# A change to a kernel

A Trainium2 kernel in Tile. Each change is traced through the code before it is run; then its result is given, and at the end why.

## The inputs

From the reference program:

~~~python
D_MODEL = 1024
BATCH = 1
SEQ = 512
DEPTH = 2
N_MIXERS = 2
N_POOL_LAYERS = (DEPTH + 1) // 2
N_ATTN_LAYERS = DEPTH // 2
ALPHA = (2.0 * DEPTH) ** 0.25
BETA = (8.0 * DEPTH) ** -0.25
LN_EPS = 1e-5
POOL_WINDOWS = (2, 4, 8, 16)
N_GROUPS = len(POOL_WINDOWS)
GROUP_W = D_MODEL // N_GROUPS
HEAD_DIM = 64
N_HEADS = D_MODEL // (2 * HEAD_DIM)
V_DIM = 2 * HEAD_DIM
D_ATTN = N_HEADS * V_DIM
Q_BLOCK = 128
NUM_BUCKETS = 32
MAX_EXACT = NUM_BUCKETS // 2
MAX_DISTANCE = 128
D_FF = ((int(math.ceil(8 * D_MODEL / 3)) + 255) // 256) * 256
kernel_name = "hybrid_pool_diffattn_deepnorm"
_drawn_inputs = setup_inputs
def setup_inputs(seed: int = 0) -> dict:
    key = jax.random.key(seed)
    ks = jax.random.split(key, 20)
    f32 = jnp.float32
    nrm = lambda k, s: jax.random.normal(k, s, f32)
    x = nrm(ks[0], (BATCH, SEQ, D_MODEL))
    pool_w = nrm(ks[1], (N_POOL_LAYERS, N_GROUPS, GROUP_W, GROUP_W)) * (GROUP_W ** -0.5) * BETA
    pool_scale = 1.0 + 0.02 * nrm(ks[2], (N_POOL_LAYERS, D_MODEL))
    w_qk = nrm(ks[3], (N_ATTN_LAYERS, D_MODEL, 2 * D_ATTN)) * (D_MODEL ** -0.5)
    w_v = nrm(ks[4], (N_ATTN_LAYERS, D_MODEL, D_ATTN)) * (D_MODEL ** -0.5) * BETA
    w_qkv = jnp.concatenate([w_qk, w_v], axis=-1)
    w_o = nrm(ks[5], (N_ATTN_LAYERS, D_ATTN, D_MODEL)) * (D_ATTN ** -0.5) * BETA
    lam_p = 0.1 * nrm(ks[6], (N_ATTN_LAYERS, 4, HEAD_DIM))
    subln_g = 1.0 + 0.02 * nrm(ks[7], (N_ATTN_LAYERS, V_DIM))
    rel_table = 0.5 * nrm(ks[8], (NUM_BUCKETS, N_HEADS))
    w_gate = nrm(ks[9], (DEPTH, D_MODEL, D_FF)) * (D_MODEL ** -0.5) * BETA
    w_up = nrm(ks[10], (DEPTH, D_MODEL, D_FF)) * (D_MODEL ** -0.5) * BETA
    w_down = nrm(ks[11], (DEPTH, D_FF, D_MODEL)) * (D_FF ** -0.5) * BETA
    ln_mix_g = 1.0 + 0.02 * nrm(ks[12], (DEPTH, D_MODEL))
    ln_mix_b = 0.02 * nrm(ks[13], (DEPTH, D_MODEL))
    ln_ffn_g = 1.0 + 0.02 * nrm(ks[14], (DEPTH, D_MODEL))
    ln_ffn_b = 0.02 * nrm(ks[15], (DEPTH, D_MODEL))
    return {"x": x, "pool_w": pool_w, "pool_scale": pool_scale, "w_qkv": w_qkv, "w_o": w_o,
            "lam_p": lam_p, "subln_g": subln_g, "rel_table": rel_table, "w_gate": w_gate,
            "w_up": w_up, "w_down": w_down, "ln_mix_g": ln_mix_g, "ln_mix_b": ln_mix_b,
            "ln_ffn_g": ln_ffn_g, "ln_ffn_b": ln_ffn_b}
def setup_inputs(seed=0):
    import zlib
    import numpy as np
    out = dict(_drawn_inputs(seed))
    spreads = {}
    factors = {'pool_scale': 8.0, 'subln_g': 8.0}
    for name, (base, spread) in spreads.items():
        noise = np.random.default_rng([zlib.crc32(name.encode()), seed]).standard_normal(out[name].shape)
        drawn = base * np.exp(spread * noise) if base else spread * noise
        out[name] = __import__('jax').numpy.asarray(drawn.astype(out[name].dtype))
    for name, factor in factors.items():
        out[name] = (out[name] * factor).astype(out[name].dtype)
    return out
~~~

## The kernel

This version passes the check below. Parts that the changes do not touch are left out, as marked.

~~~python
import math
from contextlib import ExitStack
import ml_dtypes
import numpy as np
import concourse.bass as bass
import concourse.tile as tile
from concourse import mybir
from concourse._compat import with_exitstack
from concourse.masks import make_identity
F32 = mybir.dt.float32
F32R = mybir.dt.float32r
BF16 = mybir.dt.bfloat16
# ... lines 13 to 15 left out
S = 512
# ... lines 17 to 20 left out
SB = S // P
FB = FF // P
HEADS = 8
# ... lines 24 to 41 left out
RAWS = 5
HALF = FB // 2
DOWN = ("P1", "Q5", "P6", "Q3", "P7", "P2", "Q4")
# ... lines 45 to 50 left out
ORDER = "f0 f1 f2 f3 p3 f4 p4 f5 p5 p6 p7 p8 p9 p10".split()
# ... lines 52 to 56 left out
AFFINE = {("P6", 2): (0, 1), ("P6", 3): (1, 1), ("Q3", 1): (2, 0), ("Q3", 2): (3, 0)}
GATE = ("P1", "Q5", "P6", "Q3", "P7", "P2", "Q4")
BEGUN = ("P6", "Q5", "P7", "Q3", "Q4")
BY_DMA = (0, 3, 4, 5)
PAIRS = [(0, 2), (2, 2), (4, 2), (6, 2), (8, 2), (10, 1)]
@with_exitstack
def trunk(ctx, tc, x, wall, pscale, lam_p, subln, table, lng, lnb, band, first, onehot, out):
    nc = tc.nc
    keep = ctx.enter_context(tc.tile_pool(name="keep", bufs=1))
    ps = ctx.enter_context(tc.tile_pool(name="ps", bufs=8, space=bass.MemoryType.PSUM))
    dram = ctx.enter_context(tc.tile_pool(name="dram", bufs=1, space=bass.MemoryType.DRAM))
    def bank(name):
        return ps.tile([P, 512], F32, tag="bank", name=name)
    xt = keep.tile([P, 2, 2, KB, 256], F32R, name="xt")
    def region(name):
        return keep.tile([P, 8192], F32R, tag="region", name=name)
    pooled = region("pooled").rearrange("p (i k t) -> p i k t", i=2, k=KB)
    ph, pl = pooled[:, 0], pooled[:, 1]
    def weight_pair(name):
        return tuple(
            keep.tile([P, 1024], F32R, tag=f"w{q}", name=f"{name}{q}", bufs=WBUFS) for q in "hl"
        )
    first_pair = weight_pair("pw0")
    res = keep.tile([P, SB, D], F32, name="res")
    def load_x(s):
        for d in range(2):
            c = slice(d * 512, (d + 1) * 512)
            nc.sync.dma_start(out=res[:, s, c], in_=x[s * P : (s + 1) * P, c])
    parts = {}
# ... lines 86 to 91 stand in the diff
    def rows_of_ffn(layer, c):
        g = list(range(c, c + 2 * EARLY[layer]))
        g += [c + 4 * k + i for k in PRE for i in (0, 3)]
        for kind, i in units(layer):
            g += [c + 2 * i + j for j in range(2)] if kind == "f" else [c + 4 * i + j for j in range(4)]
        return g + list(range(c + 2 * FB, c + 3 * FB))
    order_of_rows = (
        [vrow[0], vrow[0] + 1, vrow[3], vrow[3] + 1, qrow, qrow + 1, vrow[0], vrow[0] + 1]
        + [qrow + 2, qrow + 3, vrow[2], vrow[2] + 1]
        + list(range(qrow + 4, qrow + 2 * HEADS))
    )
    rows_of_wall = [0, 1] + rows_of_ffn(0, 2)
    attn = len(rows_of_wall)
    mixw = qrow + 2 * HEADS
    rows_of_wall += order_of_rows
    last_rows = len(rows_of_wall)
    rows_of_wall += [mixw + r for r in (4, 2, 3, 5, 6, 7)]
    rows_of_wall += rows_of_ffn(1, qrow + 3 * HEADS)
    total = len(rows_of_wall)
    added = {attn + 6 + r: vrow[1] + r for r in range(2)}
    added.update({last_rows + 1 + r: mixw + 6 + r for r in range(2)})
    by_dma = {attn + c for c in (9, *range(12, 24))}
    by_dma |= {last_rows + c for c in BY_DMA}
    def fetch(upto):
        while fetched[0] < min(upto, total):
            c = fetched[0]
            raws[c] = keep.tile([P, 1024], F32, tag="raw", name=f"raw{c}", bufs=RAWS)
            nc.sync.dma_start(out=raws[c], in_=wall[rows_of_wall[c]])
            if c in added:
                nc.gpsimd.dma_start(out=raws[c], in_=wall[added[c]], accum_op=ALU.add)
            fetched[0] += 1
    def split(dst_h, dst_l, src, scale=1.0, low=None):
        if scale != 1.0:
            nc.scalar.mul(dst_h, src, scale)
            nc.vector.scalar_tensor_tensor(
                dst_l, src, scale, dst_h.bitcast(F32), op0=ALU.mult, op1=ALU.subtract
            )
        else:
            nc.scalar.copy(dst_h, src)
            (low or nc.vector).tensor_tensor(dst_l, src, dst_h.bitcast(F32), op=ALU.subtract)
# ... lines 132 to 138 stand in the diff
                nc.scalar.copy(h, raw)
                nc.scalar.mul(l, raw, -1.0)
                nc.gpsimd.dma_start(
                    out=l, in_=wall[rows_of_wall[c]].bitcast(F32R), accum_op=ALU.add
                )
            else:
                split(h, l, raw, low=low)
            parts[c] = (h, l)
            divided[0] += 1
    def weights(c):
        ready(c + 1)
        return parts[c]
    def mm3(acc, a, b, start, stop):
        (ah, al), (bh, bl) = a, b
        nc.tensor.matmul(acc, ah, bh, start=start, stop=False)
        nc.tensor.matmul(acc, ah, bl, start=False, stop=False)
        nc.tensor.matmul(acc, al, bh, start=False, stop=stop)
    ident = keep.tile([P, P], F32, name="ident")
    make_identity(nc, ident)
    mhalf = keep.tile([P, 1], F32, name="mhalf")
    nc.gpsimd.memset(mhalf, -0.5)
    eps_t = keep.tile([P, 1], F32, name="eps_t")
    nc.gpsimd.memset(eps_t, EPS)
# ... lines 162 to 176 left out
    def residual(s, d, acc, scale=ALPHA):
        z = res[:, s, d * 512 : (d + 1) * 512]
        nc.vector.scalar_tensor_tensor(z, z, scale, acc, op0=ALU.mult, op1=ALU.add)
# ... lines 180 to 185 left out
    def spread_of(n, s):
        mv = keep.tile([P, 2], F32, tag="mv", name=f"mv{n}_{s}", bufs=2)
        nc.vector.bn_aggr(mv, stats.pop((n, s)))
        rs = keep.tile([P, 1], F32, tag="rs", name=f"rs{n}_{s}", bufs=2)
        nc.vector.tensor_scalar(rs, mv[:, 1:2], scalar1=EPS, scalar2=None, op0=ALU.add)
        nc.gpsimd.tensor_tensor(rs, rs, mhalf, op=ALU.pow)
        scales[n, s] = (mv, rs)
    def norm(n, s, done=None):
        if (n, s) not in scales:
            spread_of(n, s)
        mv, rs = scales.pop((n, s))
        z = res[:, s, :]
        if not done:
            nc.vector.tensor_scalar(
                z, z, scalar1=mv[:, 0:1], scalar2=rs, op0=ALU.subtract, op1=ALU.mult
# ... lines 201 to 203 left out
        halves = [slice(d * 512, (d + 1) * 512) for d in range(2)]
        for c in halves:
            nc.vector.scalar_tensor_tensor(
                z[:, c], z[:, c], mv[:, 0:1], gb[:, 0, c], op0=ALU.subtract, op1=ALU.mult
            )
        for c in halves:
            nc.vector.scalar_tensor_tensor(
                z[:, c], z[:, c], rs, gb[:, 1, c], op0=ALU.mult, op1=ALU.add
            )
            done(s, c)
    def affine(n, s, d=None):
# ... lines 215 to 217 left out
        nc.vector.tensor_tensor(z, z, gb[:, 0, c], op=ALU.mult)
        nc.vector.tensor_tensor(z, z, gb[:, 1, c], op=ALU.add)
    turns = {}
    def transposed(n, s):
        turns[n, s] = [bank(f"pt{n}_{s}_{i}") for i in range(2)]
        for kk in range(KB):
            nc.tensor.transpose(
                turns[n, s][kk // 4][:, kk % 4 * P : (kk % 4 + 1) * P],
                res[:, s, kk * P : (kk + 1) * P],
                ident,
            )
    def turned(n, s, kept=None):
        for i, pt in enumerate(turns.pop((n, s))):
# ... lines 231 to 244 left out
            split(*(xt[:, s // 2, j, 4 * i : 4 * i + 4, o : o + P] for j in range(2)), y)
    def turned_apart(n, s):
# ... lines 247 to 257 left out
        def in_full(i):
            for k in range(4):
                a, bias, scale = affine_of(i, k)
                nc.vector.tensor_scalar(
                    ys[i][:, k, :], a, scalar1=scale, scalar2=bias, op0=ALU.mult, op1=ALU.add
# ... lines 263 to 269 left out
        for i in (1, 0):
            nc.vector.tensor_tensor(ls[i], ys[i], hs[i].bitcast(F32), op=ALU.subtract)
# ... lines 272 to 278 left out
    def tall_step(step):
# ... lines 280 to 282 left out
        else:
            nc.gpsimd.dma_start(out=talls[0], in_=two_rows(step), accum_op=ALU.add)
    lines = dram.tile([HEADS, LINE], F32, name="lines")
    ctx.enter_context(tc.manual_schedule())
    with tc.tile_pool(name="pool", bufs=1) as pp:
# ... lines 288 to 291 left out
        nc.scalar.dma_start(out=d0, in_=first)
# ... lines 293 to 295 left out
        fetch(1)
        load_x(2)
        fetch(2)
        load_x(3)
        fetch(3)
# ... lines 301 to 314 left out
        xnh, xnl = (
            xt[:, i].rearrange("p a k s -> p (a k s)").rearrange("p (s d) -> p s d", s=SB)
            for i in range(2)
        )
        def split_x(s, d, low=None):
            c = slice(d * 512, (d + 1) * 512)
            split(xnh[:, s, c], xnl[:, s, c], res[:, s, c], low=low)
# ... lines 322 to 325 left out
        warm = bank("warm")
# ... lines 327 to 331 left out
        split(fh[:16, :, 0:16], fl[:16, :, 0:16], d0)
        split_x(0, 1)
        split(sch, scl, scrow)
# ... lines 335 to 338 left out
        def scale_weights(c):
            raw = raws[c]
            for j in range(2):
                r = raw[:, j * 512 : (j + 1) * 512].rearrange("p (k e) -> p k e", k=2)
                nc.vector.tensor_tensor(
# ... lines 344 to 346 left out
                    op=ALU.mult,
                )
        def pool_weights(c):
            h, l = weight_pair(f"pw{c}") if c else first_pair
            split(h, l, raws.pop(c))
# ... lines 352 to 356 left out
        made = {(0, g): bank(f"pool0_{g}") for g in range(4)}
        def spread():
            for c in range(2):
                scb.append(bank(f"sc{c}"))
# ... lines 361 to 383 left out
        def split_pooled(half, *groups):
            for g in groups:
                c = slice(half * 256, (half + 1) * 256)
                split(
# ... lines 388 to 392 left out
        def mixed(s, *ds):
            if s not in mixes:
                mixes[s] = [bank(f"mix{s}_{d}") for d in range(2)]
# ... lines 396 to 418 left out
        for g in range(4):
            made[1, g] = bank(f"pool1_{g}")
# ... lines 421 to 445 left out
        line = pp.tile([HEADS, LINE], F32, name="line")
        far = pp.tile([HEADS, 1], F32, name="far")
        nc.gpsimd.memset(line[:, NEAR:], 0.0)
        split(tbh, tbl, tb)
# ... lines 450 to 453 left out
        lines_bank = bank("lines")
# ... lines 455 to 483 left out
    def ffn(layer, late):
# ... lines 485 to 490 left out
        tt = nc.vector.tensor_tensor
        with tc.tile_pool(name=f"ffn{layer}", bufs=1) as fp:
# ... lines 493 to 505 left out
            def fetch_item(j):
                p, i = items[j]
                w = 512 * PAIRS[i][1]
                t = keep.tile([P, 1024], F32, tag="raw", name=f"r{layer}_{j}", bufs=RAWS)[:, :w]
                src = {"P1": 0, "P2": 2, "Q3": 3}
                if p in src:
                    nc.sync.dma_start(out=t, in_=block(i, src[p]))
                else:
                    m = {"Q5": 0, "P6": 3, "P7": 1, "Q4": 2}[p]
                    nc.sync.dma_start(out=t, in_=tsum[m, i, :, :w])
                drops[j] = t
            def refill():
                while held[0] < RAWS:
                    if fetched[0] < c1:
                        fetch(fetched[0] + 1)
# ... lines 521 to 544 left out
            def pair_chunks(k):
# ... lines 546 to 562 left out
                for w in order_of.split(", "):
# ... lines 564 to 576 left out
            halves = {j: parts[c0 + j] for j in range(divided[0] - c0)}
            finished = set(halves)
# ... lines 579 to 581 left out
            def advance(upto, strict=False):
                upto = min(upto, len(chunks))
                while not all(j in finished for j in range(upto)):
# ... lines 585 to 588 left out
                    if kind == "sum":
                        tt(t, raws[pair[0]], raws[pair[1]], op=ALU.add)
                    elif kind == "cast":
                        halves[j] = weight_pair(f"g{layer}_{j}")
                        nc.scalar.copy(halves[j][0], t)
                    else:
                        h, l = halves[j]
                        tt(l, t, h.bitcast(F32), op=ALU.subtract)
                        finished.add(j)
# ... lines 598 to 605 left out
            def product(acc, j, lo, hi, apart=None):
                h, l = halves[j]
                if apart:
                    for i, (w, e, ks) in enumerate(apart):
                        for k in ks:
                            nc.tensor.matmul(
                                wide(acc, lo, hi), (h, l)[w][:, k * P : (k + 1) * P],
                                x_at(k, lo, hi)[e], start=i == 0 and k == ks[0],
                                stop=i == len(apart) - 1 and k == ks[-1],
                            )
                    return
                for k in range(KB):
                    mm3(
                        wide(acc, lo, hi),
                        (h[:, k * P : (k + 1) * P], l[:, k * P : (k + 1) * P]),
                        x_at(k, lo, hi),
                        k == 0,
                        k == KB - 1,
                    )
            def gated(f, pg, pu):
                sg = keep.tile([P, S], F32, tag="y", name=f"sg{layer}_{f}", bufs=2)
                nc.scalar.activation(sg, pg, AF.Silu)
                tt(hid[:, f, :], sg, pu, op=ALU.mult)
# ... lines 629 to 633 left out
            def sums_of_x():
                r0, r1 = second_half
                r2, r3 = spare(5), spare(16)
                def whole(t, a, b):
                    tt(t, quarter(a, 0, b).bitcast(F32), quarter(a, 1, b).bitcast(F32), op=ALU.add)
                def high(m, t):
                    nc.scalar.copy(xs[:, m, 0], t)
                def low(m, t):
                    tt(xs[:, m, 1], t, xs[:, m, 0].bitcast(F32), op=ALU.subtract)
# ... lines 643 to 646 left out
                tt(r1, r0, r1, op=ALU.subtract)
                high(0, r1)
                tt(r0, r2, r0, op=ALU.subtract)
                high(2, r0)
                yield
                tt(r2, r1, r2, op=ALU.subtract)
# ... lines 653 to 655 left out
                tt(r3, r3, r2, op=ALU.add)
# ... lines 657 to 667 left out
            def load_terms(k):
# ... lines 669 to 681 left out
                nc.gpsimd.dma_start(out=t[:, 0], in_=src[:, :, 1], accum_op=ALU.add)
                terms[k] = t
            def sum_terms(k):
                t = terms.pop(k)
                tt(t[:, 1, 1], t[:, 0, 0], t[:, 1, 1], op=ALU.add)
                tt(t[:, 1, 0], t[:, 1, 1], t[:, 1, 0], op=ALU.add)
# ... lines 688 to 702 left out
            def sum_hidden(k):
                first, second = hid[:, k, :256], hid[:, k, 256:]
# ... lines 705 to 707 left out
                tt(u[:, 0, :], first, second, op=ALU.subtract)
                tt(second, second, a22, op=ALU.subtract)
                tt(u[:, 1, :], a12, first, op=ALU.subtract)
                tt(u[:, 1, :], u[:, 1, :], second, op=ALU.add)
# ... lines 712 to 714 left out
                tt(v[:, :, 1, :], u, v[:, :, 0, :].bitcast(F32), op=ALU.subtract)
# ... lines 716 to 721 left out
            def split_item(j):
                w = 512 * PAIRS[items[j][1]][1]
                h, l = (t[:, :w] for t in weight_pair(f"d{layer}_{j}"))
                split(h, l, drops.pop(j))
                made[j] = (h, l)
            def left(j):
# ... lines 728 to 731 left out
                if p in ("P7", "Q3"):
                    nc.gpsimd.dma_start(out=t.bitcast(F32), in_=ssum[:, 0 if p == "P7" else 1, :, r, :])
                else:
                    q = slice(r.start + HALF, r.stop + HALF)
                    src = {
                        "P1": hid[:, r, :256], "Q5": hid[:, r, 256:], "P6": hid[:, r, :256],
                        "P2": hid[:, q, :256], "Q4": hid[:, q, 256:],
                    }[p]
                    if p == "P6":
                        tt(src, hid[:, r, 256:], src, op=ALU.subtract)
                    split(t[:, 0], t[:, 1], src)
# ... lines 743 to 752 left out
            accs = [(bank(f"g{layer}_{f}"), bank(f"u{layer}_{f}")) for f in range(early)]
# ... lines 754 to 758 left out
            def half_product(acc, j, left, start, stop, high_first=False):
                h, l = halves[j]
# ... lines 761 to 775 left out
            lefts = {
                "P1": [quarter(0, i, 0) for i in range(2)],
                "P2": [quarter(0, i, 1) for i in range(2)],
                "Q4": [quarter(1, i, 1) for i in range(2)],
            }
            for m, p in enumerate(("Q5", "P6", "P7", "Q3")):
# ... lines 782 to 796 left out
            for lo in (0, 256):
                for f in range(early):
                    for i in range(2):
# ... lines 800 to 804 left out
                        product(accs[f][i], number[f, i], lo, lo + 256, way)
# ... lines 806 to 817 left out
                if not lo:
                    for k in PRE:
                        pre_a[k], b = bank(f"A{layer}_{k}"), bank(f"B{layer}_{k}")
# ... lines 821 to 825 left out
                        half_product(b, number[k, 5, "pair"], lefts["P2"], True, True, True)
                        turn_late()
                        tt(g, both(b), g, op=ALU.add)
                        next(sums)
                    bankB = b
            def plain(f):
                k = f // 2
                j = number[f, 0]
                a = (bank(f"g{layer}_{f}"), bank(f"u{layer}_{f}"))
                for i in range(2):
                    product(a[i], j + i, 0, S, by_part if f == i == 0 else None)
# ... lines 837 to 841 left out
                if f < SB:
# ... lines 843 to 849 left out
            def strassen(k):
                names = {"P1": "A", "P6": "A", "P7": "A", "Q4": "A", "Q5": "C", "Q3": "C", "P2": "B"}
                begun = k in PRE
                banks = {"A": pre_a[k] if begun else bank(f"A{layer}_{k}"), "C": bank(f"C{layer}_{k}")}
                banks["B"] = bankB
                rows = hid[:, k : k + HALF + 1 : HALF, :]
                first, second = rows[:, :, :256], rows[:, :, 256:]
                def tile_of(i):
                    return keep.tile([P, S], F32, tag="y", name=f"sg{layer}_{k}_{i}", bufs=2)
                for p in BEGUN if begun else GATE:
                    acc = banks[names[p]]
                    j = number[k, GATE.index(p), "pair"]
                    half_product(
                        acc, j, lefts[p], p in ("P1", "Q5"), p in ("Q4", "Q3", "P2")
# ... lines 864 to 867 left out
                    elif p == "Q5":
                        nc.scalar.copy(second, acc)
                    elif p == "P6":
                        nc.scalar.copy(first, acc)
                    elif p == "Q3":
# ... lines 873 to 875 left out
                        tt(first, acc, first, op=ALU.subtract)
                    elif p == "P7":
                        tt(second, second, acc, op=ALU.subtract)
                    elif p == "P2":
# ... lines 880 to 885 left out
                    if p == "Q3":
                        behind.extend(sum_hidden(i) for i in SPARED if SPARED[i] == k)
                    if p == "P2":
                        nc.scalar.activation(both(g0), acc, AF.Silu)
                    elif p == "Q4":
                        tt(first, both(g0), first, op=ALU.mult)
                        tt(second, both(g1), second, op=ALU.mult)
# ... lines 893 to 903 left out
            def add_to(s, d, acc, scale=1.0, op=ALU.add):
                z = res[:, s, d * 512 : (d + 1) * 512]
                nc.vector.scalar_tensor_tensor(z, z, scale, acc, op0=ALU.mult, op1=op)
            def multiply(j, accs, which):
                p, i = items[j]
                wh, wl, h, l = made[j]
                first = p in ("P1", "Q5", "P2") and i == 0
                last = i == len(PAIRS) - 1
                m = PAIRS[i][1]
                for s in which:
                    for k in range(m):
                        r = slice(s * P, (s + 1) * P)
                        c = slice(k * 512, (k + 1) * 512)
                        for e, (x, y) in enumerate(((h, wh), (h, wl), (l, wh))):
                            nc.tensor.matmul(
                                accs[s], x[:, k, r], y[:, c],
                                start=first and k == 0 and e == 0,
                                stop=last and k == m - 1 and e == 2,
# ... lines 922 to 926 left out
            for p in DOWN:
                j0 = DOWN.index(p) * len(PAIRS)
                if p in ("P2", "Q4") and not final:
                    tall_step(0 if p == "P2" else 1)
                if p in ("P1", "Q5", "P2"):
                    banks[p] = [bank(f"{p}_{layer}_{s}") for s in range(2)]
                accs = banks[{"P1": "P1", "Q5": "Q5", "Q3": "Q5", "P2": "P2"}.get(p, "P1")]
                together = len(PAIRS) - (tail if p == "Q4" else 0)
                for i in range(together):
                    j = j0 + i
                    prepare(j + 5, j + 4)
                    if p == "Q4":
# ... lines 939 to 946 left out
                    if (p, i) == ("Q4", 2) and not final:
                        tall_step(2)
                    multiply(j, accs, range(2))
                    if (p, i) == ("Q5", 1):
# ... lines 951 to 955 left out
                for s in range(2):
                    if p == "P1":
                        add_to(s, 0, accs[s], ALPHA)
                    elif p == "Q5":
                        add_to(2 + s, 1, accs[s], ALPHA)
                    elif p == "P6":
                        add_to(s, 1, accs[s], ALPHA, op=ALU.subtract)
                    elif p == "Q3":
                        add_to(s, 1, accs[s])
                        stat(n, s, 1)
                    elif p == "P7":
                        add_to(2 + s, 1, accs[s], op=ALU.subtract)
                        stat(n, 2 + s, 1)
                    elif p == "P2":
                        add_to(s, 0, accs[s])
                        stat(n, s, 0)
                    elif p == "Q4":
# ... lines 973 to 994 left out
    def attention():
        n = 2
        with tc.tile_pool(name="attn", bufs=1) as ap:
# ... lines 998 to 1007 left out
            vals = ap.tile([P, SB, D], F32, name="vals")
# ... lines 1009 to 1011 left out
            nc.gpsimd.dma_start(out=short, in_=two_rows(2), accum_op=ALU.add)
# ... lines 1013 to 1019 left out
            def scalars():
                lj = ap.tile([P, HD], F32, name="lj")
                le = ap.tile([P, 2], F32, name="le")
                for i in range(2):
                    nc.vector.tensor_tensor_reduce(
                        out=lj, in0=lp[:, 2 * i, :], in1=lp[:, 2 * i + 1, :], op0=ALU.mult,
                        op1=ALU.add, scale=1.0, scalar=0.0, accum_out=le[:, i : i + 1],
# ... lines 1027 to 1029 left out
                nc.vector.tensor_scalar(
                    nlam, le[:, 1:2], scalar1=le[:, 0:1], scalar2=-LAMBDA_INIT,
                    op0=ALU.subtract, op1=ALU.add,
                )
                nc.vector.tensor_scalar(
                    gcol, gcol, scalar1=1.0 - LAMBDA_INIT, scalar2=None, op0=ALU.mult
# ... lines 1036 to 1039 left out
            lefts = {
                "P1": xt[:, 0, :, :4], "P2": xt[:, 0, :, 4:], "Q4": xt[:, 1, :, 4:],
                "P6": sums[:, 0], "Q5": sums[:, 1], "Q3": sums[:, 2], "P7": sums[:, 3],
            }
            slots = {h: whole[:, h] for h in range(HEADS)}
# ... lines 1045 to 1049 left out
            def sum_at(p, lo, hi):
                if p in ("Q5", "P7"):
                    return columns(lo, 0 if p == "Q5" else 2, hi - lo)
                if p == "P6":
# ... lines 1054 to 1057 left out
            places = {"Q5": (0, 0), "P6": (0, 1), "P7": (1, 0), "Q3": (1, 1)}
# ... lines 1059 to 1063 left out
            vs, qk, soft, outs, mid, biases, maps = {}, {}, {}, {}, {}, {}, {}
            def values(p, r, accs, w):
                wh, wl = w
                xh, xl = (lefts[p][:, i] for i in range(2))
                for s in range(2):
                    t = slice(s * P, (s + 1) * P)
                    for q in range(2):
                        kk = 2 * r + q
                        c = slice(q * 512, (q + 1) * 512)
                        for e, (a, b) in enumerate(((xh, wh), (xh, wl), (xl, wh))):
                            nc.tensor.matmul(
                                accs[s], a[:, kk, t], b[:, c],
                                start=p in ("P1", "Q5", "P2") and kk + e == 0,
                                stop=p in ("Q4", "Q3", "P2") and (kk, e) == (3, 2),
# ... lines 1078 to 1081 left out
            def split_values(h):
                vh = ap.tile([P, SB, P], F32R, tag="vh", name=f"vh{h}")
                vl = ap.tile([P, SB, P], F32R, tag="vl", name=f"vl{h}")
                split(vh, vl, vals[:, :, h * P : (h + 1) * P])
# ... lines 1086 to 1096 left out
            def split_query(h, nm, acc):
# ... lines 1098 to 1102 left out
                else:
                    hh, ll = (slots[6 if nm == "q" else 7][:, i, :] for i in range(2))
                split(hh, ll, acc, -(HD**-0.5) if nm == "q" else 1.0)
# ... lines 1106 to 1124 left out
            def scores(h, *qs):
                (qh, ql), (kh, kl) = qk[h, "q"], qk[h, "k"]
                accs = [bank(f"s{h}_{qs[0]}_{c}") for c in range(2)]
                outs = {}
                for n, q in enumerate(qs):
                    wide = max((q + 1) * P, 256)
                    outs[q] = [acc[:, 256 * n : 256 * n + wide] for acc in accs]
                for i, (a, b) in enumerate(((qh, kh), (ql, kh), (qh, kl))):
                    for q in qs:
                        for c in range(2):
                            r = slice(c * HD, (c + 1) * HD)
                            nc.tensor.matmul(
                                outs[q][c], a[r, q * P : (q + 1) * P],
                                b[r, : outs[q][c].shape[-1]],
# ... lines 1139 to 1141 left out
                for q in qs:
                    maps[h, q] = [o[:, : (q + 1) * P] for o in outs[q]]
            def softmax(h, q):
# ... lines 1145 to 1147 left out
                for c in range(2):
                    p = soft[h][c][:, OFF[q] : OFF[q] + w]
                    nc.vector.tensor_tensor_reduce(
                        out=p, in0=accs[c], in1=biases[h][:, w - 1 :: -1] if w < S else biases[h][:, ::-1],
                        op0=ALU.add, op1=ALU.min, scale=1.0, scalar=3.0e38,
# ... lines 1153 to 1158 left out
            def combine(h, q):
# ... lines 1160 to 1163 left out
                nc.vector.tensor_scalar(
                    p1[:, r], p1[:, r], scalar1=sm[:, q, 1:2], scalar2=nlam,
                    op0=ALU.mult, op1=ALU.mult,
                )
                nc.vector.scalar_tensor_tensor(
                    p0[:, r], p0[:, r], sm[:, q, 0:1], p1[:, r], op0=ALU.mult, op1=ALU.add
                )
            def transposed(h):
                a = soft.pop(h)[0]
                for nb, ks in enumerate(((0,), (3, 1), (2,))):
                    pt = bank(f"at{h}_{nb}")
                    o = 0
                    for k in ks:
                        for q in range(k, SB):
                            nc.tensor.transpose(
                                pt[:, o : o + P],
                                a[:, OFF[q] + k * P : OFF[q] + (k + 1) * P],
                                ident,
                            )
                            o += P
                    at = AOFF[ks[0]] + (P if ks[0] == 3 else 0)
                    split(ah[:, at : at + o], al[:, at : at + o], pt[:, :o])
            def mix(h):
                vh, vl = vs.pop(h)
                acc = bank(f"o{h}")
                for k in range(SB):
                    w0 = max((SB - k) * P, 256)
                    mm3(
# ... lines 1192 to 1195 left out
                        k == SB - 1,
# ... lines 1197 to 1201 left out
                split(sh, sl, sq, low=nc.gpsimd if h < HEADS - 1 else None)
                outs[h] = (acc, sh, sl)
            def root(h):
                acc, sh, sl = outs[h]
                ss = bank(f"ss{h}")
                nc.tensor.matmul(ss, ones, sh, start=True, stop=False)
                nc.tensor.matmul(ss, ones, sl, start=False, stop=True)
                rs = ap.tile([P, S], F32, tag="rso", name=f"rso{h}")
                nc.scalar.activation(rs, ss, AF.Ln, bias=eps_t, scale=1.0 / (2 * HD))
                nc.scalar.activation(rs, rs, AF.Exp, scale=-0.5)
                outs[h] = (acc, rs)
            def two(t):
                return t.rearrange("p (a t) -> p a t", a=2)
            def scaled(h):
                acc, rs = outs[h]
                tt = nc.vector.tensor_tensor
                nc.vector.scalar_tensor_tensor(rs, acc, gcol, rs, op0=ALU.mult, op1=ALU.mult)
                first, second = (rs[:, 256 * a : 256 * a + 256] for a in range(2))
                def halves(t):
                    return t.rearrange("p (a t) -> p a t", a=2)
                if h < 4:
                    nc.scalar.copy(comps[:, 0, h], first)
                    nc.scalar.copy(sum_at("Q5", h, h + 1)[:, 0], halves(second))
# ... lines 1225 to 1240 stand in the diff
                    whole[:, 4:6, i, :256].bitcast(F32).rearrange("p h (a t) -> p h a t", a=2)
                    for i in range(2)
                )
                nc.vector.tensor_tensor(t, a, b, op=ALU.add)
                nc.vector.tensor_tensor(t, t, sum_at("P6", 0, 2), op=ALU.add)
            def split_sum(p, lo, hi):
                a, b = places[p]
                h, l = (
                    xt[:, a, i, 4 * b + lo : 4 * b + hi].rearrange("p h (a t) -> p h a t", a=2)
                    for i in range(2)
                )
                split(h, l, sum_at(p, lo, hi))
            def left_of(p, j, e, t):
                r = slice(t * P, (t + 1) * P)
                if p == "P1":
                    return comps[:, e, j, r]
                if p in places:
                    a, b = places[p]
                    return xt[:, a, e, 4 * b + j, r]
                if p == "Q4":
                    r = slice(256 + t * P, 256 + (t + 1) * P)
                return slots[4 + j][:, e, r]
            wsum, wparts, apart = [], {}, {}
            def sum_step(step):
                if not wsum:
                    wsum.append(keep.tile([P, 2, D], F32, tag="gb", name="wsum"))
                if step in (0, 2):
                    r = mixw + step
                    nc.sync.dma_start(
                        out=wsum[0], in_=wall[r : r + 2].rearrange("r p t -> p r t")
                    )
                    return
                r = mixw + (2 if step == 1 else 6)
                for i in range(2):
                    nc.gpsimd.dma_start(out=wsum[0][:, i], in_=wall[r + i], accum_op=ALU.add)
            def sum_weights(p, i, low=None):
                h, l = weight_pair(f"o{p}{i}")
                split(h, l, wsum[0][:, i], low=low)
                wparts[p, i] = (h, l)
            def sum_cast(p, i):
                wparts[p, i] = weight_pair(f"o{p}{i}")
                nc.scalar.copy(wparts[p, i][0], wsum[0][:, i])
            def sum_low(p, i, engine=None):
                h, l = wparts[p, i]
                (engine or nc.vector).tensor_tensor(
                    l, wsum[0][:, i], h.bitcast(F32), op=ALU.subtract
                )
            def begin_apart():
                for i in range(2):
                    r = last_rows + 1 + i
                    fetch(r + 1)
                    apart[i] = raws.pop(r)
                    nc.gpsimd.dma_start(out=apart[i], in_=wall[mixw + i], accum_op=ALU.add)
            def apart_weights(p, i, low=None):
# ... lines 1295 to 1300 stand in the diff
                c = where[0]
# ... lines 1302 to 1307 stand in the diff
                todo = [(e, t, j) for t in ts for j in js for e in range(3)]
                if by_term:
                    todo.sort(key=lambda x: x[0])
                for e, t, j in todo:
                    w = wparts[p, j // 2][e == 1]
                    nc.tensor.matmul(
                        accs[t], left_of(p, j, e // 2, t), w[:, j % 2 * 512 : j % 2 * 512 + 512],
                        start=p in ("P1", "Q5", "P2") and (j, e) == (0, 0),
                        stop=p in ("Q4", "Q3", "P2") and (j, e) == (3, 2),
                        skip_group_check=True,
                    )
            def read(s, d, acc, scale=1.0, op=ALU.add):
                z = res[:, s, d * 512 : (d + 1) * 512]
                nc.vector.scalar_tensor_tensor(z, z, scale, acc, op0=ALU.mult, op1=op)
            def whole_x(t, a, b):
                nc.vector.tensor_tensor(
                    t, xt[:, a, 0, 4 * b : 4 * b + 4].bitcast(F32),
                    xt[:, a, 1, 4 * b : 4 * b + 4].bitcast(F32), op=ALU.add,
                )
            def high(m, t):
                nc.scalar.copy(sums[:, m, 0], t)
            def low(m, t):
                nc.vector.tensor_tensor(
                    sums[:, m, 1], t, sums[:, m, 0].bitcast(F32), op=ALU.subtract
# ... lines 1332 to 1334 left out
            def pair_of(name, raw):
                h, l = weight_pair(name)
                split(h, l, raw)
# ... lines 1338 to 1340 left out
            va = [bank(f"va{s}") for s in range(2)]
# ... lines 1342 to 1348 left out
            vb = [bank(f"vb{s}") for s in range(2)]
            w = take(2)
            for r in range(2):
                values("P2", r, vb, w[r])
# ... lines 1353 to 1355 left out
            combined(r1, r0, r1, ALU.subtract)
            combined(r0, r2, r0, ALU.subtract)
            combined(r2, r1, r2, ALU.subtract)
            accs = [bank(f"{nm}0") for nm in "qk"]
# ... lines 1360 to 1368 left out
            nc.gpsimd.dma_start(out=tall, in_=two_rows(3), accum_op=ALU.add)
            for s in range(2):
                combined(part(0, 0, s), va[s], part(0, 0, s), ALU.add)
# ... lines 1372 to 1374 left out
            for r in range(2):
                values("P6", r, va, wide6[r])
# ... lines 1377 to 1379 left out
            combined(r3, r3, r2, ALU.add)
# ... lines 1381 to 1387 left out
                nc.scalar.copy(part(1, 1, s), va[s])
            low(2, r3)
            load_gb(1)
            ready(where[0] + 2)
            for r in range(2):
                values("Q4", r, va, wide4[r])
            vc = [bank(f"vc{s}") for s in range(2)]
            w = take(2)
            for s in range(2):
                nc.scalar.copy(part(1, 0, s), va[s])
            ready(where[0] + 2)
            for r in range(2):
                values("Q5", r, vc, w[r])
            ah, al = (ap.tile([P, AW], F32R, tag=t, name=t) for t in ("ah", "al"))
            for t in (ah, al):
                nc.gpsimd.memset(t[:, :P].bitcast(F32), 0.0)
            last = HEADS - 1
            for h in range(HEADS):
                if h > 0:
                    combine(h - 1, 3)
                if h > 0:
                    split_values(h - 1)
                if h == 0:
# ... lines 1411 to 1418 stand in the diff
                    begin_apart()
                if h > 0:
                    accs = [bank(f"{nm}{h}") for nm in "qk"]
                    w = take(2)
                    if h < last:
                        ready(where[0] + {1: 3}.get(h, 1))
                    else:
                        for i in range(2):
                            sum_weights("P1", i)
                        sum_step(1)
                        row_weights("P2", 0)
                    query(accs[0], w[0])
                    split_query(h, "q", accs[0])
                    if h > 1:
                        root(h - 2)
                    query(accs[1], w[1])
                    if h < last:
                        ready(where[0] + {1: 4}.get(h, 2))
                    if h > 1:
                        scaled(h - 2)
                    split_query(h, "k", accs[1])
                    if h == 1:
                        w = take(2)
                        for r in range(2):
                            values("Q3", r, vc, w[r])
                        for s in range(2):
                            combined(part(0, 1, s), vc[s], part(0, 1, s), ALU.subtract)
# ... lines 1446 to 1451 stand in the diff
                    softmax(h, q)
                if h == 0:
                    for s in range(2):
                        combined(part(1, 1, s), vc[s], part(1, 1, s), ALU.subtract)
                for q in (2, 3):
                    scores(h, q)
                if h == last:
                    sum_cast("Q5", 0)
                combine(h, 0)
                if h > 0:
                    mix(h - 1)
                softmax(h, 2)
                combine(h, 1)
                softmax(h, 3)
                combine(h, 2)
            c = [bank(f"woc{t}") for t in range(2)]
            product("P1", (0, 1), c)
            combine(last, 3)
# ... lines 1470 to 1504 stand in the diff
            sum_step(3)
            early_sums()
            split_sum("Q3", 0, 2)
            split_sum("Q3", 2, 4)
            for t in range(2):
                read(2 + t, 1, d[t], ALPHA)
            for t in range(2):
                read(t, 1, c[t], ALPHA, ALU.subtract)
            split_sum("P7", 0, 4)
            for t in range(2):
                read(t, 0, e[t])
                stat(n, t, 0)
            for t in range(2):
                product("Q3", range(4), d, (t,))
                read(t, 1, d[t])
                stat(n, t, 1)
                spread_of(n, t)
                norm(n, t)
            for i in range(2):
                sum_weights("P7", i)
            load_gb(n)
            product("P7", range(4), c)
            turn(n, 0)
            for i in range(2):
                apart_weights("Q4", i)
            for t in range(2):
                read(2 + t, 1, c[t], op=ALU.subtract)
                stat(n, 2 + t, 1)
            for t in range(2):
                product("Q4", range(4), c, (t,))
# ... lines 1535 to 1553 left out
def constants():
# ... lines 1555 to 1557 left out
    first = np.zeros((16, 4, 16), np.float32)
    for g, w in enumerate(WINDOWS):
# ... lines 1560 to 1563 left out
        first[:, g] = np.where((r >= 0) & (r < w), np.float32(1.0) / cnt, 0) - (r == 0)
# ... lines 1565 to 1568 left out
    return band.astype(ml_dtypes.bfloat16), first, onehot
def layout(w):
# ... lines 1571 to 1576 left out
    def ffn(layer):
        g = cols(w["w_gate"][layer], P)
        u = cols(w["w_up"][layer], P)
        for k in range(HALF):
            f = [k, k + HALF]
            if k in SPLIT:
                halves = [m[f][:, :, h : h + 4] for m, h in ((g, 0), (u, 0), (u, 4), (g, 4))]
                pieces.append(np.stack(halves).transpose(0, 2, 1, 3, 4).reshape(4, P, 1024))
# ... lines 1585 to 1606 left out
def kernel(**inputs):
# ... lines 1608 to 1610 left out
    band, first, onehot = constants()
    arrays = {
# ... lines 1613 to 1625 left out
        "in_first": first,
# ... lines 1627 to 1640 left out
~~~

## The check

Each version is built for the chip and then run in the instruction-level simulator with its race detector on. The run must end, and the outputs must be finite and agree with the reference within bounds. A version can fail by a data race, a semaphore race, a deadlock, NaN or inf, wrong values, a read of memory that it has not written, or a refusal by the build. The simulator fills memory that was never written with NaN and refuses most reads of bytes that still belong to an earlier tile. Tile gives a tile its slot at its first write; tiles of one tag take their slots in the order in which the code first writes them, while other ready work may be reordered; a deadlock over slots is found when the kernel is built.

## Change 1, to the kernel above

~~~diff
--- before.py
+++ after.py
@@ -86,6 +86,7 @@
     raws = {}
     fetched = [0]
     divided = [0]
+    apart_rows = [0]
     attn = 2 + 3 * FB
     vrow = {c: attn + 2 * c for c in range(4)}
     qrow = attn + 8
@@ -132,7 +133,7 @@
     def ready(upto, low=None):
         while divided[0] < min(upto, total):
             c = divided[0]
-            fetch(c + RAWS)
+            fetch(c + RAWS - apart_rows[0])
             h, l = weight_pair(f"w{c}")
             raw = raws.pop(c)
             if c in by_dma:
@@ -1225,16 +1226,26 @@
                     tt(sum_at("P7", h, h + 1)[:, 0], halves(first), halves(second), op=ALU.subtract)
                     tt(comps[:, 1, h], first, comps[:, 0, h].bitcast(F32), op=ALU.subtract)
                     return
+                if h < last - 1:
+                    sums_of(h)
+                    late_split(h)
+            def sums_of(h):
+                rs = outs[h][1]
+                tt = nc.vector.tensor_tensor
+                first, second = (
+                    rs[:, 256 * a : 256 * a + 256].rearrange("p (a t) -> p a t", a=2)
+                    for a in range(2)
+                )
                 j = h - 4
                 s1, s2, s4, s3 = (sum_at(p, j, j + 1)[:, 0] for p in ("Q5", "P6", "Q3", "P7"))
-                tt(s1, s1, halves(second), op=ALU.subtract)
+                tt(s1, s1, second, op=ALU.subtract)
                 nc.vector.scalar_tensor_tensor(
-                    s2, s3, -1.0, halves(second), op0=ALU.mult, op1=ALU.subtract
-                )
-                if h < last:
-                    split(slots[h][:, 0], slots[h][:, 1], rs)
+                    s2, s3, -1.0, second, op0=ALU.mult, op1=ALU.subtract
+                )
                 if j > 1:
-                    tt(s4, halves(first), s2, op=ALU.add)
+                    tt(s4, first, s2, op=ALU.add)
+            def late_split(h):
+                split(slots[h][:, 0], slots[h][:, 1], outs[h][1])
             def early_sums():
                 t = sum_at("Q3", 0, 2)
                 a, b = (
@@ -1295,6 +1306,7 @@
                 h, l = weight_pair(f"o{p}{i}")
                 split(h, l, apart[i], low=low)
                 wparts[p, i] = (h, l)
+                apart_rows[0] -= p == "Q4"
                 if p == "P6":
                     nc.gpsimd.dma_start(out=apart[i], in_=wall[mixw + 4 + i], accum_op=ALU.add)
             def row_weights(p, i):
@@ -1302,6 +1314,7 @@
                 wparts[p, i] = weights(c)
                 where[0] += 1
                 if c == last_rows:
+                    apart_rows[0] = 2
                     divided[0] += 2
                     where[0] += 2
             def product(p, js, accs, ts=(0, 1), by_term=False):
@@ -1411,8 +1424,6 @@
                     scalars()
                 if 1 < h <= SB + 1:
                     affine(n - 1, h - 2)
-                if h == SB + 2:
-                    sum_step(0)
                 if h + 1 < HEADS:
                     load_bias(h + 1)
                 if h == last:
@@ -1446,6 +1457,8 @@
                     transposed(h - 1)
                 if h == last:
                     apart_weights("P6", 0, nc.gpsimd)
+                if h == SB + 2:
+                    sum_step(0)
                 start_scores(h)
                 scores(h, 0, 1)
                 for q in range(2):
@@ -1470,35 +1483,39 @@
             sum_low("Q5", 0)
             split_values(last)
             root(last - 1)
+            scaled(last - 1)
+            split_sum("Q5", 0, 2)
             row_weights("P2", 1)
-            split_sum("Q5", 0, 2)
             product("P1", (2, 3), c)
+            e = [bank(f"woe{t}") for t in range(2)]
+            product("P2", (0, 1), e)
+            transposed(last)
+            sum_cast("Q5", 1)
+            sum_low("Q5", 1, nc.gpsimd)
+            sums_of(last - 1)
             for t in range(2):
                 read(t, 0, c[t], ALPHA)
-            e = [bank(f"woe{t}") for t in range(2)]
-            product("P2", (0, 1), e)
-            scaled(last - 1)
-            sum_weights("Q5", 1)
-            sum_step(2)
-            transposed(last)
+            split_sum("P6", 0, 2)
+            apart_weights("P6", 1, nc.gpsimd)
+            late_split(last - 1)
             d = [bank(f"wod{t}") for t in range(2)]
             product("Q5", (0, 1), d)
-            split_sum("P6", 0, 2)
             mix(last)
-            apart_weights("P6", 1)
             product("P6", (0, 1), c)
             root(last)
             split_sum("Q5", 2, 3)
             split_sum("P6", 2, 3)
-            for i in range(2):
-                row_weights("Q3", i)
             product("Q5", (2,), d)
+            product("P6", (2,), c)
             product("P2", (2,), e)
-            product("P6", (2,), c)
+            row_weights("Q3", 0)
             scaled(last)
+            sums_of(last)
             split_sum("Q5", 3, 4)
             split_sum("P6", 3, 4)
-            split(slots[last][:, 0], slots[last][:, 1], outs[last][1])
+            late_split(last)
+            row_weights("Q3", 1)
+            sum_step(2)
             product("Q5", (3,), d, by_term=True)
             product("P6", (3,), c, by_term=True)
             product("P2", (3,), e, by_term=True)
~~~

### Trace

1. Hunks in order.
 - `apart_rows = [0]`: a Python counter only.
 - `ready`: the prefetch bound becomes `c + RAWS - apart_rows[0]` (tag `raw`, 5 slots).
 - `scaled`: its tail becomes `sums_of` and `late_split`, and heads 6 and 7 no longer run them inside `scaled` (`rso`, `sum_at`, `slots`).
 - `apart_weights`: decrements the counter for "Q4".
 - `row_weights`: sets the counter to 2 at `last_rows`.
 - `sum_step(0)` moves later within h = 6 (tag `gb`, `wsum`).
 - Tail: `scaled(6)`, `sums_of(6)`, `late_split(6)`, the reads of `c`, the weight builds, `sum_step(2)` and some products move. Two low parts go to GpSimd.

2. Prefetch. Is the raw count right? With L = `last_rows`, `begin_apart` holds L+1 and L+2 outside `raws`.
 - `row_weights("P2", 0)`, c = L, counter 0: `fetch(L+5)` reaches L+4. Live are L, L+1, L+2, L+3, L+4, which is five. Then counter = 2, `divided` goes to L+3 and `where` to L+3.
 - `row_weights("P2", 1)`, c = L+3: `fetch(L+6)` adds L+5 into the slot L gave up.
 - `row_weights("Q3", 0)`, c = L+4: `fetch(L+7)` adds L+6 in the slot of L+3, whose reader is an earlier `scalar.copy`/`scalar.mul`.
 - `row_weights("Q3", 1)`, c = L+5: `fetch(L+8)` adds L+7 after L+4 was read.
 The two apart tiles plus three rows make five each time. The bound never drops below c+3, so `raws.pop(c)` finds its key. The two "Q4" calls return the counter to 0, since `-= p == "Q4"` subtracts 1 twice. The list is mutated, so no scope rule bites.

3. Could the sync queue hang? `sum_step(2)` is now issued behind L+7, which waits only for the scalar reads of L+4 in `row_weights("Q3", 0)`. Those wait for weight slots and nothing from `sum_step(2)`. Its first compute reader is `sum_weights("P7", i)`, after `sum_step(3)`. No cycle appears.

4. Weight slots, tags `wh`/`wl`. Order before and after the change: P1 0, P1 1, P2 0, P6 0, Q5 0, P2 1, Q5 1, P6 1, Q3 0, Q3 1. The order is unchanged; only positions among products move. `WBUFS` is on a line left out, but the passing code writes P2 1 before `product("P1", (2, 3), c)` while P1 1, P2 0, P6 0 and Q5 0 are still needed, so at least five slots exist.
 Now P6 1 is built before `product("Q5", (0, 1), d)`. Live then: P6 0, Q5 0, P2 1, Q5 1, P6 1, with P1 and P2 0 released by products placed earlier in the code. Five fit. Q3 0 and Q3 1 come after the (0, 1) products of Q5 and P6: P2 1, Q5 1, P6 1, Q3 0, Q3 1, five again. A rotating assignment also works: P6 1 takes P2 0's slot, Q3 0 takes P6 0's, Q3 1 takes Q5 0's.

5. Does `wsum` hold the right rows? At h = 6 `sum_step(0)` loads rows 0 and 1. The last affine that reads `gb` is at h = 5, since `1 < h <= SB + 1` with SB = 4, so the tag is free of its old reader. At h = 7 `sum_weights("P1", i)` reads it, then `sum_step(1)` adds rows 2 and 3. `sum_cast("Q5", 0)`, `sum_low("Q5", 0)`, `sum_cast("Q5", 1)` and `sum_low("Q5", 1, nc.gpsimd)` all stand before `sum_step(2)` overwrites it. Tile orders that DMA after the GpSimd read. The cast on ScalarE precedes the low part in code, so `h` is written first.

6. GpSimd operands. `sum_low` reads `wsum` and `h` and writes `l`, all in SBUF. `apart_weights("P6", 1, nc.gpsimd)` has the form already used for index 0. The Trainium skill's PSUM page bars GpSimd from PSUM; none is touched. The accumulate DMA into `apart[1]` follows the split that reads it, and Tile tracks that pair. Engine legality stands.

7. Does head 6's `rs` survive to its new readers? `rso` has one slot in pool `attn` (bufs=1). `root(6)`, then `scaled(6)` writes `rs` in place, then `sums_of(6)`, then `late_split(6)`; `root(last)`, the next writer of the tag, follows both. For head 7, `scaled`, `sums_of` and `late_split` follow in that order. In the loop, `scaled(h - 2)` reaches heads 0 to 5; heads 4 and 5 satisfy `h < last - 1`, so all four late heads get both steps exactly once.

8. Arithmetic of `sums_of`: `second` is already viewed as two halves, the same shape as `halves(second)`. s1, s2 and, for j = 2 and 3, s4 = first + s2 are as before; the split now follows s4, and neither writes the other's source. `outs[h][1]` is `rs`, set in `root`.

9. Readers of the moved sums. `split_sum("Q5", 0, 2)` and `split_sum("P6", 0, 2)` need j = 0, 1, made by heads 4 and 5 in the loop. `split_sum("Q5", 2, 3)` and `("P6", 2, 3)` follow `sums_of(6)`; the (3, 4) splits follow `sums_of(last)`. `product("P2", (2,), e)` reads `slots[6]` after `late_split(6)`; j = 3 follows `late_split(last)`. `split_query` may park a query in `slots[6]` or a key in `slots[7]`, but scores end within the loop, before these writes. The storage behind `sum_at` for P6 and Q3 is left out; the reorder makes those writes later, not earlier, and still before their printed readers.

10. PSUM. Bank order stays c, ss6, e, three `at`, d, o7, ss7. `scaled(6)` now frees o6 before e is written, so pressure falls; at the end c, e, d (six), o7 and ss7 make eight of eight, as before. Does the delayed `read(t, 0, c[t], ALPHA)` see P6 terms? It stands after `product("P1", (2, 3), c)` and before `product("P6", (0, 1), c)`, so the write waits for the read. The skill's PSUM page allows a synchronised read in mid accumulation. P6 carries no start, so it adds on.

11. Swapping `product("P6", (2,), c)` with `product("P2", (2,), e)` touches different banks and changes no start flag: e opens at j = 0 and d opens at Q5's j = 0. Their weights (P2 1, Q5 1, P6 1) are all written earlier in the code.

12. Weighing. The riskiest new access is the early P6 1 weight pair together with the raw prefetch. Steps 2 and 4 close them with five live tiles each, and every awaited release stands earlier in the code. No wrong row, stale tile or cycle was found; the remaining doubt is the left-out `sum_at` storage and `WBUFS`. The forecast is that the version passes.

Verdict before the run: it passes the check (chance of passing: 88 in 100).

### Result

The version passed the check.

## Why change 1 passed

A near version deadlocked:

~~~text
DeadlockException: Deadlock detected!
Tile raw105_5896 (needed by I-5897, InstDMACopy from kernel.py::119) is waiting for a slot of tag 'raw' of pool 'keep' (bufs=5); all of that tag's slots are held by raw102_5734, raw103_5736, raw104_5879, raw97_5202, raw98_5326.
If the tiles on a line above must be live at the same time, raise bufs= for their tag or give some of them another tag.
  line 1651, in kernel: with tile.TileContext(nc) as tc:
~~~

From that version to this one:

~~~diff
--- before.py
+++ after.py
@@ -87,4 +87,5 @@
     fetched = [0]
     divided = [0]
+    apart_rows = [0]
     attn = 2 + 3 * FB
     vrow = {c: attn + 2 * c for c in range(4)}
@@ -133,5 +134,5 @@
         while divided[0] < min(upto, total):
             c = divided[0]
-            fetch(c + RAWS)
+            fetch(c + RAWS - apart_rows[0])
             h, l = weight_pair(f"w{c}")
             raw = raws.pop(c)
@@ -1306,4 +1307,5 @@
                 split(h, l, apart[i], low=low)
                 wparts[p, i] = (h, l)
+                apart_rows[0] -= p == "Q4"
                 if p == "P6":
                     nc.gpsimd.dma_start(out=apart[i], in_=wall[mixw + 4 + i], accum_op=ALU.add)
@@ -1313,4 +1315,5 @@
                 where[0] += 1
                 if c == last_rows:
+                    apart_rows[0] = 2
                     divided[0] += 2
                     where[0] += 2
~~~

The place most easily broken is the prefetch on the five-slot tag `raw`. `begin_apart` pops two rows from `raws` and keeps their slots until `apart_weights("Q4", i)`. With `last_rows` = 96, those are raw97 and raw98, which the message lists among the holders.

The near version fetched `c + RAWS`. At c = 101 it asked for raw105 while raw102, raw103, raw104, raw97 and raw98 held all five slots. Rows 102 to 104 belong to `rows_of_ffn(1, qrow + 3 * HEADS)`, and no printed line of `attention` reads them.

`row_weights("Q3", 1)` issues that DMA on `nc.sync` ahead of the moved `sum_step(2)`, which uses the same queue. `sum_weights("P7", i)` needs the latter, and its weight pairs are first written before the "Q4" pairs that would release raw97 and raw98. This closing of the cycle is likely, since the message names only the holders.

`fetch(c + RAWS - apart_rows[0])` stops at raw103 for c = 101. Live are raw97, raw98, raw101, raw102 and raw103, and raw103 waits only for the reads of raw100.

The kernel before the change also had `fetch(c + RAWS)`. There `sum_step(2)` preceded both "Q3" rows, so a late raw105 did not stand in front of it.

The deciding rule, that held slots block a first write, comes from the message; the counts come from the code.

On a chip. No chip run of this version is shown, and a pass in the simulator leaves that open.

The trace in hindsight. Step 9's "later, not earlier" is too wide: `sums_of(last - 1)` now stands ahead of `read(t, 0, c[t], ALPHA)` and `sums_of(last)` ahead of `row_weights("Q3", 1)`, which those sums used to follow. Neither of these lines names `sum_at`, so no harm came of it. Steps 2 and 3 decided it: two apart rows plus three prefetched rows make five, and the row ahead of `sum_step(2)` waits only for reads of L+4. With L = 96 the recount gives the same rows, and the near version's holders show the count that the subtraction prevents.

Step 4 rested on a guess: `WBUFS` is on a left-out line, and P2 1 may simply wait for its slot there, so "at least five slots exist" is not proved by the place in the passing code that the step cites. Step 9 left open the unprinted storage behind `sum_at`. The pass settles that neither stopped the build or spoiled the values in this simulator run.

To carry over. When a load is moved behind a prefetch on the same in-order queue, count the prefetch's slots with tiles popped aside included, and check that the slot it awaits is not released only by work that needs the moved load.
